# A change to a kernel

A Trainium2 kernel in raw Bass. Each change is traced through the code before it is run; then its result is given, and at the end why.

## The inputs

From the reference program:

~~~python
D_MODEL = 2048
BATCH = 1
SEQ = 256
DEPTH = 1
MIX_WIDTH = D_MODEL
ATTN_WIDTH = MIX_WIDTH // 2
CONV_WIDTH = MIX_WIDTH - ATTN_WIDTH
N_HEADS = 8
HEAD_DIM = ATTN_WIDTH // N_HEADS
QK_DIM = HEAD_DIM // 2
CONV_K = 3
D_FF = ((8 * D_MODEL + 3 * 256 - 1) // (3 * 256)) * 256
N_BUCKETS = 32
MAX_DISTANCE = 128
Q_BLOCK = 128
NORM_EPS = 1e-6
SUBLN_EPS = 1e-5
IN_COLS = 3 * ATTN_WIDTH + 3 * CONV_WIDTH
N_META = 16
HEAD_DIM_2 = 64
RWKV_HEADS = 16
RWKV_WIDTH = RWKV_HEADS * HEAD_DIM_2
FOX_HEADS = 16
FOX_WIDTH = FOX_HEADS * HEAD_DIM_2
DECAY_LORA = 96
AAA_LORA = 96
GATE_LORA = 256
D_FF_2 = -(-8 * D_MODEL // (3 * 256)) * 256
RMS_EPS = 1e-6
GN_EPS = 64e-5
ATTN_SCALE = HEAD_DIM_2 ** -0.5
RWKV_SPLITS = (RWKV_WIDTH, 2 * RWKV_WIDTH, 3 * RWKV_WIDTH,
               3 * RWKV_WIDTH + DECAY_LORA, 3 * RWKV_WIDTH + DECAY_LORA + AAA_LORA)
RWKV_COLS = 3 * RWKV_WIDTH + DECAY_LORA + AAA_LORA + GATE_LORA
FOX_SPLITS = (FOX_WIDTH, 2 * FOX_WIDTH, 3 * FOX_WIDTH)
def setup_inputs(seed=0):
    out = dict(first_inputs(seed))
    for name, value in second_inputs(seed + 1).items():
        if name != "x":
            out[name + "_2"] = value
    return out
def setup_inputs(seed=0):
    import zlib
    import numpy as np
    out = dict(_drawn_inputs(seed))
    spreads = {}
    factors = {'lambda_q1': 3.548,
     'lambda_q2': 56.63,
     'norm1_g_2': 2.999,
     'rwkv_w2_2': 8.0,
     'rwkv_a0_2': 7.363,
     'rwkv_k_k_2': 64.0,
     'rwkv_k_a_2': 5.288,
     'rwkv_gn_w_2': 30.381,
     'rwkv_gn_b_2': 64.0,
     'fox_q_norm_g_2': 8.0,
     'fox_k_norm_g_2': 8.0,
     'norm2_g_2': 8.0}
    for name, (base, spread) in spreads.items():
        noise = np.random.default_rng([zlib.crc32(name.encode()), seed]).standard_normal(out[name].shape)
        drawn = base * np.exp(spread * noise) if base else spread * noise
        out[name] = __import__('jax').numpy.asarray(drawn.astype(out[name].dtype))
    for name, factor in factors.items():
        out[name] = (out[name] * factor).astype(out[name].dtype)
    return out
~~~

## The kernel

This version passes the check below. Parts that the changes do not touch are left out, as marked.

~~~python
import itertools
import math
from contextlib import ExitStack
import numpy as np
import concourse.bass as bass
from concourse import mybir
P = 128
D = 2048
SEQ = 256
META = 16
TOK = META + SEQ
KT = D // P
FF = 5632
FT = FF // P
HEADS = 8
# ... lines 16 to 20 left out
CT = 1024 // P
LANES = 16
# ... lines 23 to 27 left out
GATE0 = RWKV_COLS + 3 * 1024 + LANES
# ... lines 29 to 34 left out
MASKED = -1e30
# ... lines 36 to 41 left out
ALU = mybir.AluOpType
ACT = mybir.ActivationFunctionType
AX = mybir.AxisListType.X
def constants():
# ... lines 46 to 51 stand in the diff
    s, t = p[:, None], p[None, :]
    parts["gram_mask"] = np.concatenate([s < t, s <= t], axis=1)
    i, j = p[:, None] % BLOCK, np.arange(BLOCK)[None, :]
    parts["upper8"] = (i < j) & (i // 8 == j // 8)
# ... lines 56 to 59 left out
    parts["joins"] = np.concatenate(joins, axis=1)
    parts["ident_blocks"] = i == j
    parts["room"] = np.zeros((P, 640))
    parts["chunk_starts"] = np.ones((P, META + 2 * P + 3))
# ... lines 64 to 75 stand in the diff
    n = np.maximum(dist, 0)
    exact = BUCKETS // 2
    nf = np.maximum(n, exact).astype(np.float32)
    large = exact + (np.log(nf / np.float32(exact)) / np.float32(math.log(MAX_DIST / exact))
                     * np.float32(BUCKETS - exact)).astype(np.int32)
    bucket = np.where(n < exact, n, np.minimum(large, BUCKETS - 1))
    hot = np.zeros((P, dist.size))
    hot[bucket, np.arange(dist.size)] = 1
    parts["bucket_hot"] = hot
    parts["line_mask"] = np.tile(np.where(dist >= 0, 0.0, MASKED), (P, 1))
    at, out = {}, []
    n = 0
    for name, a in parts.items():
        at[name] = (n, n + a.shape[1])
        out.append(a.astype(np.float32))
        n += a.shape[1]
    return np.concatenate(out, axis=1), at
class Order:
    def __init__(self, sem, steps):
        self.sem, self.steps, self.next = sem, {s: n + 1 for n, s in enumerate(steps)}, 0
        assert len(self.steps) == len(steps)
    def did(self, step):
        self.next += 1
        assert self.steps[step] == self.next, (step, self.steps[step], self.next)
        return self.sem, 1
    def after(self, step):
        return self.sem, self.steps[step]
# ... lines 103 to 111 left out
def transformer_pair_kernel(nc, a, out, table_at):
    ctx = ExitStack()
    with ctx:
        sb = lambda name, shape, dt=F32: ctx.enter_context(nc.sbuf_tensor(name, shape, dt))
        sem = lambda name: ctx.enter_context(nc.semaphore(name))
# ... lines 117 to 119 left out
        act = sb("act", [P, 2, KT, TOK], F32R)
        act_hi, act_lo = act[:, 0], act[:, 1]
        res = sb("res", [P, KT, TOK])
        n_tab = max(e for n, (b, e) in table_at.items() if n not in ("bucket_hot", "line_mask"))
        tab = sb("tab", [P, n_tab])
        T = {n: tab[:, b:e] for n, (b, e) in table_at.items() if e <= n_tab}
# ... lines 126 to 128 left out
        ones = sb("ones", [P, P])
# ... lines 130 to 141 left out
        psum = ctx.enter_context(nc.psum_tensor("psum", [P, 8, 512], F32))
        def area(at, *shape):
            n = int(np.prod(shape))
            v = arena[:, at:at + n]
            if len(shape) == 2:
                v = v.rearrange("p (a b) -> p a b", b=shape[1])
            elif len(shape) == 3:
                v = v.rearrange("p (a b c) -> p a b c", b=shape[1], c=shape[2])
# ... lines 150 to 155 stand in the diff
                                        ACT.Copy)
        def root_hi(rows, n):
            nc.scalar.activation(root[0:LANES, 0:n], rows, ACT.Sqrt)
            return nc.scalar.activation(rows, rows, ACT.Sqrt)
        def root_lo(rows, n):
            return nc.vector.tensor_tensor(root[32:32 + LANES, 0:n], rows, root[0:LANES, 0:n].bitcast(F32),
# ... lines 162 to 171 left out
        X = slice(META, TOK)
# ... lines 173 to 190 left out
        full = range(0, KT, UNIT_K)
# ... lines 192 to 223 left out
        L["lora"].extra = [cols(w_in2, k, GATE0 - LANES, 0, 64) for k in full]
# ... lines 225 to 262 left out
        def unit_hi(lin, i, s, halves=range(2)):
# ... lines 264 to 269 left out
            for h in halves:
                nc.scalar.activation(w_hi[:, s % 2, 2 * h:2 * h + 2, 0:wd],
                                     w_raw[:, s % RAW, 2 * h:2 * h + 2, 0:wd],
                                     ACT.Copy).then_inc(hi_ready, 1)
# ... lines 274 to 293 left out
        def unit_mm(lin, i, s, tiles, k0, tok, start, stop, first_of_bank=None, back=3, bank_wait={},
# ... lines 295 to 297 left out
            def begin(m, place):
                if start and place is not None and place >= 0:
                    wait(pe, acc_free, lin.t0 + lin.tiles * i + place - back)
                    if m in bank_wait:
                        pe.wait_ge(*bank_wait[m])
# ... lines 303 to 374 left out
        def stream_pe(lin, tok, hooks={}, widths=(P,) * 4, ks=None, made=0, bank_wait={}, by_k=None,
# ... lines 376 to 379 left out
            def body(i):
                tok = R_TOK if r_tiles(lin, i) else all_tok
                ntok = 512 if lin in wide else tok.stop - tok.start
                for s in range(n):
# ... lines 384 to 388 left out
                    bank = first_bank(lin, i, g)
# ... lines 390 to 395 left out
                    unit_mm(lin, i, s, tiles, k0, tok, k == 0, k == size - 1, back=7 if apart else 3,
                            mid=mid.get((i, s) if isinstance(i, int) else None, {}),
                            bank_wait=bank_wait.get((i, s) if isinstance(i, int) else None, {}),
# ... lines 399 to 429 left out
        def side_hi(first, lin, u, n):
# ... lines 431 to 436 left out
            nc.scalar.activation(side_view(w_hi, u % 2, 4 * n, 4), side_view(w_raw, u % RAW, 4 * n, 4),
                                 ACT.Copy).then_inc(hi_ready if n % 2 else side_hi_ready, 1)
# ... lines 439 to 522 left out
        def down_act(lin, act_base):
            def body(i, slot):
# ... lines 525 to 530 left out
                nc.scalar.activation(act_hi[:, 4 * slot:4 * slot + 4, X], hid[:, bass.ds(4 * i, 4), :],
                                     ACT.Copy).then_inc(act_hi_ready, 1)
# ... lines 533 to 553 left out
        def rows_unit(slot, x0, banks, first, last, b_done, mid=None):
            pe = nc.tensor
            for b in range(2):
                half = slice(META + b * P, META + (b + 1) * P)
# ... lines 558 to 594 left out
        def rows_pe(lin, lo_base):
            pe = nc.tensor
            def body(i, slot):
# ... lines 598 to 600 left out
                for s in range(4):
# ... lines 602 to 606 left out
                    for b in range(2):
                        out_rows = psum[:, 2 * s + b, :]
                        half = slice(META + b * P, META + (b + 1) * P)
                        for k in range(UNIT_K):
                            w1, w0 = w_hi[:, s % 2, k], w_lo[:, s % 2, k]
                            x1, x0 = act_hi[:, 4 * slot + k, half], act_lo[:, 4 * slot + k, half]
# ... lines 613 to 657 left out
        SQ = area(14400, KT, TOK)
        sq_done, sums_done, mean_done, var_done, inv_done, rstd_done = (
            sem(n) for n in ("sq_done", "sums_done", "mean_done", "var_done", "inv_done", "rstd_done"))
        NORM = {n: q for q, n in enumerate(("pre", "fpre", "n1", "n2"))}
        sum_sq = sb("sum_sq", [P, TOK])
        def norm_inv(name, tok, bank=4):
            n = tok.stop - tok.start
            def f():
                nc.vector.wait_ge(mean_done, NORM[name] + 1)
                nc.vector.tensor_scalar(inv[:, tok], psum[:, bank, 0:n], 1.0 / D, RMS_EPS,
                                        ALU.mult, ALU.add).then_inc(var_done, 1)
                nc.vector.wait_ge(var_done, NORM[name] + 1)
                nc.vector.reciprocal(inv[:, tok], inv[:, tok]).then_inc(inv_done, 1)
            return f
        def norm_rstd(name, tok):
            def f():
                nc.scalar.wait_ge(inv_done, NORM[name] + 1)
                nc.scalar.activation(rstd[:, tok], inv[:, tok], ACT.Sqrt).then_inc(rstd_done, 1)
            return f
        ACT_BASE, LO_BASE, at, at_lo = {}, {}, 0, 0
        for n in ("w_in", "w_out", "ffn", "down", "rkv", "branch", "w_o", "ffn2", "down2"):
            ACT_BASE[n], LO_BASE[n] = at, at_lo
            at += L[n].iters if n.startswith("down") else KT
            at_lo += L[n].iters if n.startswith("down") else KT
# ... lines 682 to 693 left out
        def part_hi(name, src, k, tok, gain=None):
            if k % 4 == 0:
                parts_free(name, k)
            nc.scalar.activation(act_hi[:, k, tok], src, ACT.Copy,
# ... lines 698 to 720 left out
        n_part = area(3 * KT * SEQ + 3 * SEQ, 4, TOK)
        row_sq, row_sum, row_std = small[:, 24:32], small[:, 60:62], small[:, 62:64]
        NORM_BANK = 3
        (post_rows, post_sq, post_total, post_std, post_rstd, scaled_act, scaled_dve, post_turned,
         post_added, group_sq, group_half, group_sum) = (sem(n) for n in (
             "post_rows", "post_sq", "post_total", "post_std", "post_rstd", "scaled_by_act", "scaled_by_dve",
             "post_turned", "post_added", "group_sq", "group_half", "group_sum"))
        class GroupNorm:
            def __init__(self, nth, tok, squares=None, parts=None, bank=4):
                self.nth, self.tok, self.bank = nth, tok, bank
                self.squares, self.parts = (SQ, n_part) if squares is None else (squares, parts)
            def group_square(self, g):
                nc.scalar.activation(self.squares[:, 4 * g:4 * g + 4, 0:self.tok.stop - self.tok.start],
# ... lines 734 to 751 stand in the diff
                self.q, self.lin, self.gain = q, lin, gain
                self.nxt, self.gain_next, self.tok, self.norm = nxt, gain_next, tok, norm
            def rows(self, g, b):
                return psum[:, post_banks(g)[b], :]
# ... lines 756 to 775 left out
            def scale_act(self, g, b):
                nc.scalar.wait_ge(post_rstd, 2 * self.q + b + 1)
                nc.scalar.activation(f_rows[:, b, UNIT_C * g:UNIT_C * (g + 1)], self.rows(g, b), ACT.Copy,
# ... lines 779 to 784 left out
            def turned(self, k):
                bank = (7, 0, 1, 2, 3, 0, 1, 2)[k // 2] - (k == 1)
                return psum[:, bank, SEQ * (k % 2):SEQ * (k % 2) + SEQ]
            def turn(self, *ks):
                pe, q = nc.tensor, self.q
                for k in ks:
# ... lines 791 to 799 left out
                    for b in range(2):
                        mm = pe.transpose(self.turned(k)[:, b * P:(b + 1) * P],
                                          f_rows[:, b, k * P:(k + 1) * P], ident)
                    mm.then_inc(post_turned, 1)
            def pe_hooks(self):
                return {0: [lambda: self.turn(*range(6))], 1: [lambda: self.turn(*range(6, 12))],
                        2: [lambda: self.turn(*range(12, KT))]}
            def add(self, k):
                nc.vector.wait_ge(post_turned, 16 * self.q + (k + 1 if k < 2 else k // 2 * 2 + 2))
                nc.vector.scalar_tensor_tensor(out=res[:, k, X], in0=self.turned(k), scalar=self.gain(k),
                                               in1=res[:, k, X], op0=ALU.mult, op1=ALU.add) \
                    .then_inc(post_added, 1)
            def hi(self, *ks):
                for k in ks:
                    nc.scalar.wait_ge(post_added, 16 * self.q + k + 1)
                    part_hi(self.nxt, res[:, k, self.tok], k, self.tok, self.gain_next(k))
            def lo(self, k):
                part_lo(self.nxt, res[:, k, self.tok], k, self.tok, self.gain_next(k))
            def act_end(self):
                half = lambda s, h: unit_hi(L[self.nxt], 0, s, [h])
# ... lines 820 to 831 left out
                half(1, 0)
                self.hi(4)
                half(1, 1)
                self.hi(5, 6, 7)
                half(2, 0)
                self.hi(8)
                half(2, 1)
# ... lines 839 to 841 left out
                half(3, 0)
                self.hi(12)
                half(3, 1)
# ... lines 845 to 853 left out
            def dve_end(self):
# ... lines 855 to 863 left out
                for k in range(1, KT):
# ... lines 865 to 872 left out
                self.lo(KT - 1)
            def norm_inv(self):
                norm_inv(self.norm, self.tok, NORM_BANK)()
                nc.vector.wait_ge(rstd_done, NORM[self.norm] + 1)
            def bank_wait(self):
                return {NORM_BANK: (var_done, NORM[self.norm] + 1)}
        x_in = area(0, 2, D)
        meta_in = area(2 * D, D)
        line_tab = area(3 * D, 2, SEQ + P - 1)
        rows_in = area(3 * D + 800, 2, P)
        bias_in = area(3 * D + 800 + 256, HEADS)
        s_x = [sem(f"x_loaded{g}") for g in range(4)]
        s_meta, s_ident, s_tab, s_line, s_lam = (
            sem(n) for n in ("meta_loaded", "ident_loaded", "tables_loaded", "line_tables_loaded",
                             "lambda_loaded"))
        s_rows = [sem("rows_loaded0"), sem("rows_loaded1")]
# ... lines 889 to 900 stand in the diff
        ROWS = ([("norm_mix_pre", 0, G_PRE), ("norm_mix_post", 0, G_POST), ("norm_ffn_pre", 0, G_FPRE),
                 ("norm_ffn_post", 0, G_FPOST), ("conv_norm_gain", 0, G_CONV), ("conv_w", 0, W_CONV),
                 ("subln_gain", 0, G_SUBLN)]
                + [("norm1_g_2", 1, G_N1), ("norm2_g_2", 1, G_N2), ("rwkv_a0_2", 1, V_A0),
                   ("rwkv_k_k_2", 1, V_KK), ("rwkv_k_a_2", 1, V_KA), ("rwkv_r_k_2", 1, V_RK),
# ... lines 906 to 912 stand in the diff
                c = slice(512 * g, 512 * g + 512)
                sp.dma_start(x_in[:, :, c], x[:, :, c]).then_inc(s_x[g], 16)
            lin = L["w_in"]
            quarter(0)
            quarter(1)
            for u in range(4):
                sp.dma_start(w_raw[:, u], lin.units[u](0)).then_inc(raw_ready[u], 16)
# ... lines 920 to 922 left out
        def rows_load(eng, group):
            eng.wait_ge(cleared, 1)
            n = 0
            for name, g, r in ROWS:
# ... lines 927 to 937 left out
                eng.dma_start(rows_in[r:r + v.shape[0], g, 0:v.shape[1]], v).then_inc(s_rows[g], 16)
# ... lines 939 to 942 left out
            for r, c0, rows_n, width in ((MU_RKV, 0, 24, P), (MU_W, 3072, 1, LORA),
                                         (MU_A, 3072 + LORA, 1, LORA), (MU_G, 3072 + 2 * LORA, 2, P)):
                eng.dma_start(rows_in[r:r + rows_n, 1, 0:width],
# ... lines 946 to 948 left out
            for r, name in ((G_FQ, "fox_q_norm_g_2"), (G_FK, "fox_k_norm_g_2")):
                for h in range(2):
                    eng.dma_start(rows_in[r:r + 1, 1, h * RHD:(h + 1) * RHD], a[name]) \
                        .then_inc(s_rows[1], 16)
                    n += 1
            return n
        ROWS0 = sum(g == 0 for name, g, r in ROWS)
# ... lines 956 to 961 stand in the diff
            sp.dma_start(bias_in[0:BUCKETS, :], a["rel_bias"]).then_inc(s_line, 16)
            for n, name in enumerate(("lambda_q1", "lambda_k1", "lambda_q2", "lambda_k2")):
                sp.dma_start(lam_in[:, n, :], a[name].broadcast_to([P, QK])).then_inc(s_lam, 16)
        lines = area(3 * D + 800 + 256 + 8, HEADS, SEQ + P - 1)
        def start_pe_x(g):
# ... lines 967 to 973 stand in the diff
                if g:
# ... lines 975 to 983 stand in the diff
                pe.transpose(psum[:, 0, 0:P], rows_in[:, 0], ident).then_inc(*start_pe.did("vec0"))
        def start_pe_vec1():
            pe = nc.tensor
            pe.wait_ge(s_tab, 16)
# ... lines 988 to 993 stand in the diff
                pe.wait_ge(*start_dve.after("bias_parts"))
                pe.wait_ge(acc_free, L["w_in"].t0 + 8)
            for h in (2 * n, 2 * n + 1):
                if h >= 2:
                    pe.wait_ge(*start_dve.after(("line", h - 2)))
                pe.matmul(psum[:, 6 + h % 2, 0:SEQ + P], bias_r[:, h:h + 1].broadcast_to([2 * BUCKETS, P]),
                          hot_r, start=True, stop=True) \
                    .then_inc(*start_pe.did(("line", h)))
        def start_act_x(g):
# ... lines 1003 to 1009 stand in the diff
            for k in range(4 * g, 4 * g + 4):
                if k % 2 == 0:
                    s.wait_ge(*start_dve.after(("x", k)))
                else:
                    s.wait_ge(*start_act.after(("x", k)))
                part_hi("w_in", res[:, k, X], k, X, va(G_PRE + k))
                if k in (0, 3):
                    unit_hi(L["w_in"], 0, 0, [k // 3])
        def start_act_lambda():
            nc.scalar.wait_ge(*start_dve.after("l_sum"))
            nc.scalar.activation(lam[:, 2:4], lam[:, 0:2], ACT.Exp).then_inc(*start_act.did("exp_lambda"))
        def start_dve_clear():
            v = nc.vector
            v.memset(rows_in, 0.0).then_inc(cleared, 1)
            v.memset(ones[:, :], 1.0)
            v.memset(lam[:, 7:8], RMS_EPS)
        def start_dve_x(g):
# ... lines 1027 to 1033 stand in the diff
            for k in range(4 * g, 4 * g + 4):
                part_lo("w_in", res[:, k, X], k, X, va(G_PRE + k))
                if k in (0, 3):
                    unit_lo(L["w_in"], 0, 0, [k // 3])
        def start_dve_vec1():
# ... lines 1039 to 1044 stand in the diff
            v.wait_ge(*start_dve.after("l_mul"))
            v.tensor_reduce(lam[:, 0:2], lam_in[:, 0::2], AX, ALU.add) \
                .then_inc(*start_dve.did("l_sum"))
            v.tensor_scalar(lam[:, 5:6], va(G_SUBLN), 1.0 - LAMBDA_INIT, None, ALU.mult) \
                .then_inc(*start_dve.did("subln"))
# ... lines 1050 to 1054 left out
            v.tensor_copy(bias_r[0:BUCKETS, :], bias_in[0:BUCKETS, :]).then_inc(*start_dve.did("bias_hi"))
            v.wait_ge(*start_dve.after("bias_hi"))
            v.tensor_tensor(bias_r[BUCKETS:2 * BUCKETS, :], bias_in[0:BUCKETS, :],
                            bias_r[0:BUCKETS].bitcast(F32), ALU.subtract) \
                .then_inc(*start_dve.did("bias_parts"))
# ... lines 1060 to 1071 left out
        q_t, k_t, v_t, gb_t, gc_t, hc_t = (proj[:, CT * n:CT * (n + 1)] for n in range(6))
# ... lines 1073 to 1077 left out
        H = HEADS
# ... lines 1079 to 1081 left out
        for i in range(H + 2):
            at_pe_steps += [("scores", i)] * (i < H) + [("o", i - 2)] * (i >= 2) + [("wt", i - 1)] * (1 <= i <= H)
            at_act_steps += [("o", i - 2), ("osq", i - 2)] * (i >= 2) + [("wt", i - 1)] * (1 <= i <= H)
            at_act_steps += [("exp", i)] * (i < H)
            if i < H:
# ... lines 1087 to 1089 left out
        at_pe_steps += ["osum"] + [("spread", h) for h in range(H)] + ["csum"]
# ... lines 1091 to 1096 left out
        at_pe = Order(sem("attn_pe"), at_pe_steps)
        at_act = Order(sem("attn_act"), at_act_steps)
        at_dve = Order(sem("attn_dve"), at_dve_steps)
        conv_z = sem("conv_z")
        mx, sums, rs = small[:, 0:8], small[:, 8:16], small[:, 16:24]
        rows_sm = small2[0:H, 0:SEQ]
        CONV_DST = [gc_t, hc_t, gb_t]
        n_side_conv = L["conv"].iters
        def mixer_pe(side):
            pe = nc.tensor
            pe.wait_ge(*start_dve.after(("line", H - 1)))
            side(4)
            pe.wait_ge(proj_done, L["w_in"].iters)
            for n in range(4):
                for j in range(4):
                    b, h = divmod(4 * n + j, H)
                    mm = pe.transpose(psum[:, n, j * P:(j + 1) * P], v_t[:, h, b * P:(b + 1) * P], ident)
                mm.then_inc(*at_pe.did(("v", n)))
            side(2)
            for i in range(H + 2):
                if i < H:
# ... lines 1118 to 1121 left out
                    for b in range(2):
                        for c in range(2):
                            r = slice(c * QK, (c + 1) * QK)
                            n = P * (b + 1)
                            mm = pe.matmul(psum[:, 2 * (i % 2) + c, P * b:P * b + n],
                                           q_t[r, i, b * P:(b + 1) * P], k_t[r, i, 0:n],
# ... lines 1128 to 1140 left out
                if 1 <= i <= H:
# ... lines 1142 to 1145 left out
                    pe.transpose(wt[:, 0:P], w[:, 0:P], ident)
                    pe.transpose(wt[:, P:2 * P], w[:, P:2 * P], ident)
                    pe.transpose(wt[:, 2 * P:3 * P], w[:, 2 * P:3 * P], ident) \
                        .then_inc(*at_pe.did(("wt", h)))
# ... lines 1150 to 1156 stand in the diff
            pe.wait_ge(*at_act.after("orstd"))
            for h in range(H):
                if h >= 4:
                    pe.wait_ge(*at_dve.after(("a", h - 4)))
                pe.matmul(psum[:, 2 + h % 4, 0:SEQ], ident[0:H, h:h + 1].broadcast_to([H, P]),
# ... lines 1162 to 1165 left out
        def mixer_conv_sum():
            pe = nc.tensor
            for j in (0, 2, 4, 6, 7):
# ... lines 1169 to 1172 left out
                mm = pe.matmul(psum[:, 5, 0:SEQ], ones[:, :], gc_t[:, j], start=j == 0, stop=j == CT - 1)
            mm.then_inc(*at_pe.did("csum"))
        def mixer_act(side):
            s = nc.scalar
            side(4)
            for n in range(4):
                s.wait_ge(*at_pe.after(("v", n)))
                s.activation(v_tok[:, n // 2, (n % 2) * 512:(n % 2 + 1) * 512], psum[:, n, :],
                             ACT.Copy).then_inc(*at_act.did(("v", n)))
            side(2)
            for i in range(H + 2):
                if i >= 2:
                    h = i - 2
                    s.wait_ge(*at_pe.after(("o", h)))
                    s.activation(q_t[:, h], psum[:, 5, 0:SEQ], ACT.Copy) \
                        .then_inc(*at_act.did(("o", h)))
                    s.activation(k_t[:, h], psum[:, 5, 0:SEQ], ACT.Square) \
                        .then_inc(*at_act.did(("osq", h)))
                if 1 <= i <= H:
                    h = i - 1
                    s.wait_ge(*at_pe.after(("wt", h)))
                    s.activation(wt_buf[:, h % 2], psum[:, 4, 0:384], ACT.Copy) \
                        .then_inc(*at_act.did(("wt", h)))
                if i < H:
# ... lines 1197 to 1208 left out
                side({0: 7, H - 1: 9, H: 6, H + 1: 4}.get(i, 13))
            table(ACT.Sqrt)
            for j in range(CT):
                s.wait_ge(conv_z, j + 1)
                s.activation(gc_t[:, j], hc_t[:, j], ACT.Copy, scale=va(W_CONV + 2 * CT + j)) \
# ... lines 1214 to 1222 left out
            def c_hi(j):
                s.wait_ge(*at_dve.after(("c", j)))
                s.activation(act_hi[:, CT + j, X], hc_t[:, j], ACT.Copy).then_inc(act_hi_ready, 1)
# ... lines 1226 to 1228 left out
            for j in range(CT):
# ... lines 1230 to 1232 left out
                s.activation(act_hi[:, j, X], v_t[:, j], ACT.Copy).then_inc(act_hi_ready, 1)
# ... lines 1234 to 1242 left out
        def mixer_dve(side):
            v = nc.vector
            side(6)
            for i in range(H + 1):
                if i < H:
# ... lines 1248 to 1293 left out
                    side({0: 6, H - 1: 8}.get(i, 12))
# ... lines 1295 to 1374 left out
        def part_lo_n(name, src, k, nth):
            nc.vector.wait_ge(act_hi_ready, ACT_BASE[name] + nth + 1)
# ... lines 1377 to 1418 left out
        def place(*shape):
            nonlocal at0
            v = area(at0, *shape)
            at0 += int(np.prod(shape))
# ... lines 1423 to 1452 left out
        rows_kk = small2[0:LANES]
# ... lines 1454 to 1489 left out
        rd, ra, rp = (Order(sem(n), s) for n, s in (("rwkv_dve", rw_dve_steps), ("rwkv_act", rw_act_steps),
# ... lines 1491 to 1506 left out
        def rwkv_pool():
# ... lines 1508 to 1524 left out
            g.dma_start(f_bias[32:32 + LANES, :], a["fox_f_bias_2"].rearrange("a h -> h a")) \
                .then_inc(fox_bias_loaded, 16)
            g.wait_ge(post_added, 2 * KT)
# ... lines 1528 to 1549 left out
        def blocks_of(bank, nq):
            return psum[:, bank, 0:BLOCK * nq].rearrange("p (q t) -> p q t", q=nq)
        PRO_SLOTS, STEP_SLOTS = 20, 31
        def rwkv_pe(side):
            pe = nc.tensor
# ... lines 1555 to 1561 stand in the diff
                else:
                    mm.then_inc(kk_used, 1)
            def front(j):
                b = j % 2
# ... lines 1566 to 1579 left out
            for j in range(8):
                side(4)
                pe.wait_ge(*rd.after(("rk", j)))
                pe.matmul(psum[:, 0, 0:TOK], T["head_sum"], diff[:, 0], start=True, stop=True) \
# ... lines 1584 to 1587 left out
                for n, src in enumerate((bh[:, c1], kh[:, c1], zt(16 + j)[:, c1], zt(16 + j)[:, PIECES[2]])):
                    pe.transpose(psum[:, 1, n * P:(n + 1) * P], src, ident)
                hs = [slice(h * RHD, (h + 1) * RHD) for h in range(2)]
                for n, src in enumerate((bh[:, 0:META], kh[:, 0:META], zt(16 + j)[:, 0:META])):
                    for h in range(2):
                        mm = pe.matmul(psum[mh[h], 2, n * RHD:(n + 1) * RHD], src[hs[h]],
                                       ident[hs[h], hs[h]], start=True, stop=True)
# ... lines 1595 to 1623 left out
                def product(bank, l, r_, step, nq=5):
                    for q in range(nq):
                        for b in range(4 if q < 4 else 2):
                            mm = pe.matmul(psum[rows32(b), bank, cols32(q)], l[rows32(b), q], r_[rows32(b), q],
# ... lines 1628 to 1748 left out
                side(2 if j < 7 else 1)
                pe.wait_ge(*rd.after(("ys", j)))
                pe.matmul(psum[:, 3, 0:SEQ], T["head_center"], ys, start=True, stop=True) \
                    .then_inc(*rp.did(("yc", j)))
# ... lines 1753 to 1759 stand in the diff
            pe.wait_ge(*rd.after("ylo"))
            for j in range(8):
                b, g2 = j % 2, gate_w[j % 4]
                pe.wait_ge(loaded_g2[j % 4], 16 * (j // 4 + 1))
# ... lines 1764 to 1776 left out
        def shifted(n):
# ... lines 1778 to 1783 left out
            nc.scalar.activation(shifts[n % 3][0:rows], z[0:rows, n, 0:TOK], ACT.Copy,
# ... lines 1785 to 1799 left out
        def lerps(f, i, s):
            some = lambda ns: [lambda n=n: f(n) for n in ns]
            t = 4 * (i - 1)
            at = lambda s: s if i == 6 else (i, s)
            return {at(s): some(range(t, t + 3)), at(4): some([t + 3])}
# ... lines 1805 to 1809 left out
        def rwkv_act(side):
# ... lines 1811 to 1835 left out
            for j in range(8):
# ... lines 1837 to 1845 left out
                def decay(dst, at, sign):
                    scale = sign * DECAY_SCALE
                    s.activation(dst[:, 0:META], ld_meta[:, at:at + META], ACT.Exp, scale=scale)
                    s.activation(dst[:, META:TOK].rearrange("p (c t) -> p c t", c=2),
                                 ld_chunks[:, :, at:at + P], ACT.Exp, scale=scale)
# ... lines 1851 to 1861 left out
                s.activation(toks.rearrange("p a b -> p (a b)"), psum[:, 1, :], ACT.Copy)
                for h in range(2):
                    ins = s.activation(tokm[mh[h]].rearrange("p a b -> p (a b)"),
                                       psum[mh[h], 2, 0:3 * RHD], ACT.Copy)
                ins.then_inc(*ra.did(("toks", j)))
                side(6)
                def copy(dst, src):
                    return s.activation(dst, src, ACT.Copy)
                def evac(step, of, dst, bank, nq=5):
                    s.wait_ge(*of)
                    copy(dst, blocks_of(bank, nq)).then_inc(*ra.did((step, j)))
# ... lines 1873 to 2168 left out
        fd, fa, fp = (Order(sem(n), s) for n, s in (("fox_dve", fd_steps), ("fox_act", fa_steps),
# ... lines 2170 to 2190 left out
        def fox_dve(side):
# ... lines 2192 to 2211 left out
            ins.then_inc(*fd.did("zeros"))
            v.wait_ge(*fd.after("zeros"))
            v.memset(qn[0][C_ROW[0]:C_ROW[0] + 1], 1.0)
            v.memset(qn[1][C_ROW[1]:C_ROW[1] + 1], 1.0).then_inc(*fd.did("ones"))
# ... lines 2216 to 2272 left out
        def fox_pool():
            g = nc.gpsimd
            g.wait_ge(*fd.after("ones"))
# ... lines 2276 to 2287 left out
        def fox_act(side):
# ... lines 2289 to 2311 left out
            def weights(j):
                s.wait_ge(*fp.after(("wt", j)))
                s.activation(fwt, psum[:, 0:2, 0:384], ACT.Copy)
                s.activation(fwm[0:META], psum[0:META, 3, :].rearrange("p (h t) -> p h t", h=2),
                             ACT.Copy).then_inc(*fa.did(("wt", j)))
            def outs(j):
                s.wait_ge(*fp.after(("o", j)))
                s.activation(fq[:, j, X], psum[:, 2, 0:SEQ], ACT.Copy).then_inc(*fa.did(("o", j)))
# ... lines 2320 to 2351 left out
        def fox_pe(side):
# ... lines 2353 to 2373 left out
            for j in range(8):
                for n, rows in enumerate((slice(0, 32), qk_rows[1])):
                    at = 14 - 2 * j
# ... lines 2377 to 2460 left out
        merged = area(FOX_AT + 8 * TOK, KT, SEQ)
# ... lines 2462 to 2482 left out
        def branch_evac(i, g):
# ... lines 2484 to 2486 left out
            for m in range(4):
# ... lines 2488 to 2491 left out
                v.tensor_tensor(dst, psum[:, b:b + 1, 0:SEQ], gate_tiles[KT * g + 4 * i + m], ALU.mult) \
# ... lines 2493 to 2497 left out
        def add_evac(i, g):
            lin, v = L["w_o"], nc.vector
            for m in range(4):
                wait_tile(lin, i, g, m)
                t, b = res[:, bass.ds(4 * i + m, 1), X], first_bank(lin, i, g) + m
                v.tensor_tensor(t, psum[:, b:b + 1, 0:SEQ], t, ALU.add).then_inc(acc_free, 1)
        y_out = area(14400, 2, D)
        res_blocks = area(14400, KT, SEQ)
# ... lines 2506 to 2508 left out
        def block_turn(g):
            c = slice(4 * g, 4 * g + 4)
            for k in range(4 * g, 4 * g + 4):
                ins = nc.vector.transpose(res_blocks[:, k], res[:, k, X])
            ins.then_inc(blocks_done, 1)
        def blocks_store():
            nc.gpsimd.wait_ge(blocks_done, 4)
            rows_at = res_dram.rearrange("(c i) (k a j) -> a i k c j", i=BLOCK, k=KT, j=BLOCK)
            for q in range(4):
                part = res_blocks[BLOCK * q:BLOCK * (q + 1)].rearrange("p k (c j) -> p k c j", j=BLOCK)
                for k in range(KT):
                    nc.gpsimd.dma_start(rows_at[q][:, k], part[:, k]).then_inc(blocks_out, 16)
        def rows_load_back():
            nc.gpsimd.wait_ge(blocks_out, 16 * 4 * KT)
# ... lines 2523 to 2537 left out
        PRE_BANK = 7
        pre = GroupNorm(0, X, bank=PRE_BANK)
        LAST_MEAN = 3
        last_norm = GroupNorm(3, X, area(6144, KT, SEQ), area(6144 + KT * SEQ, 4, SEQ), LAST_MEAN)
# ... lines 2542 to 2548 left out
        def _(sp):
# ... lines 2550 to 2565 left out
        def _(pe):
            start_pe_x(0)
            start_pe_x(1)
            stream_pe(L["w_in"], X, both(
# ... lines 2570 to 2576 stand in the diff
            rows_out_pe(L["w_out"], parts_wait("w_out"), mixer_conv_sum)
            stream_pe(L["ffn"], X, p.pe_hooks(), by_k=LO_BASE["ffn"], mid={(0, 4): {2: p.group_mean}},
                      bank_wait={(0, 4): p.bank_wait()})
            p = posts[1]
            down_pe(L["down"], LO_BASE["down"])
            stream_pe(L["rkv"], ALL, p.pe_hooks(), by_k=LO_BASE["rkv"], mid={(1, 0): {2: p.group_mean}},
                      bank_wait={(1, 0): p.bank_wait()})
# ... lines 2584 to 2590 left out
            stream_pe(L["ffn2"], X, both(parts_wait("ffn2"), {4: [last_norm.group_mean]}),
                      bank_wait={(0, 4): {LAST_MEAN: (var_done, NORM["n2"] + 1)}})
            rows_pe(L["down2"], LO_BASE["down2"])
        @block.scalar
        def _(act):
            rows_load(act, 0)
            start_act_x(0)
            stream_act(L["w_in"], {1: [lambda: start_act_x(1)],
                                   2: [lambda: pre.group_square(0), lambda: pre.group_square(1),
                                       lambda: start_act_x(2)],
                                   3: [lambda: start_act_x(3)],
                                   4: [lambda: pre.group_square(2), lambda: pre.group_square(3)],
                                   (1, 2): [norm_rstd("pre", X), start_act_lambda]}, made=1)
# ... lines 2604 to 2629 left out
            for k in range(KT):
# ... lines 2631 to 2636 left out
            for k in range(KT):
# ... lines 2638 to 2641 left out
                part_hi("ffn2", res[:, k, X], k, X, vb(G_N2 + k))
# ... lines 2643 to 2647 left out
        def _(v):
# ... lines 2649 to 2651 left out
            def to_proj(i, g):
                if isinstance(i, int) and i == 0:
                    unit_lo(lin, 1, 1)
                    start_dve_vec1()
                    norm_inv("pre", X, PRE_BANK)()
                    v.wait_ge(rstd_done, NORM["pre"] + 1)
# ... lines 2658 to 2662 left out
            stream_dve(lin, to_proj, both(
                {1: [lambda: start_dve_x(1)],
                 2: [lambda: pre.group_part(0), lambda: start_dve_x(2), lambda: pre.group_part(1)],
                 3: [lambda: start_dve_x(3)],
                 4: [lambda: pre.group_part(2), lambda: pre.group_part(3)]},
                {at: [lambda n=n: start_dve_lines(n)] for n, at in enumerate(((2, 2), (2, 3), (2, 4), (3, 1)))}),
# ... lines 2669 to 2706 left out
            for k in range(8, KT):
# ... lines 2708 to 2714 left out
            for k in range(8, KT):
# ... lines 2716 to 2726 left out
            def ffn2_take(i, g):
                if isinstance(i, int) and i == 0 and g == 0:
                    unit_lo(L["ffn2"], 0, 5)
                    norm_inv("n2", X, LAST_MEAN)()
                    v.wait_ge(rstd_done, NORM["n2"] + 1)
# ... lines 2732 to 2777 left out
~~~

## The check

Each version is built for the chip and then run in the instruction-level simulator with its race detector on. The run must end, and the outputs must be finite and agree with the reference within bounds. A version can fail by a data race, a semaphore race, a deadlock, NaN or inf, wrong values, a read of memory that it has not written, or a refusal by the build. The simulator fills memory that was never written with NaN and refuses most reads of bytes that still belong to an earlier tile.

## Change 1, to the kernel above

~~~diff
--- before.py
+++ after.py
@@ -46,6 +46,12 @@
     p = np.arange(P)
     parts = {}
     parts["ident"] = np.eye(P)
+    sel = np.zeros((P, 46))
+    sel[:64, 14], sel[64:, 15] = 1, 1
+    parts["half_to_row"] = sel
+    sel = np.zeros((P, 15))
+    sel[:, 7] = 1
+    parts["tile_to_row"] = sel
     half = (p[:, None] // RHD) == (p[None, :] // RHD)
     parts["head_sum"] = half.astype(float)
     parts["head_center"] = np.eye(P) - half / RHD
@@ -64,12 +70,6 @@
     parts["chunk_starts"][:, [0, META + 1, META + P + 2]] = 0
     k = np.arange(TOK)[None, :]
     parts["fox_mask"] = np.where(k <= P + META + p[:, None], 0.0, MASKED)
-    sel = np.zeros((P, 46))
-    sel[:64, 14], sel[64:, 15] = 1, 1
-    parts["half_to_row"] = sel
-    sel = np.zeros((P, 15))
-    sel[:, 7] = 1
-    parts["tile_to_row"] = sel
     c = np.arange(LANES)[None, :]
     parts["lanes"] = (p[:, None] == c) | (p[:, None] == 32 + c)
     dist = 255 - np.arange(SEQ + P - 1)
@@ -150,6 +150,9 @@
             return v
         line_dram = nc.dram_tensor("bias_lines", [HEADS, P, SEQ + P], F32, kind="Internal").ap()
         ident = T["ident"]
+        def sum_into(name, row):
+            at = table_at[name][0] + row
+            return tab[:, at:at + P]
         def pick_lanes(j):
             return nc.scalar.activation(pick[:, :].rearrange("p (h n) -> p h n", h=2),
                                         T["lanes"][0:48, 2 * j:2 * j + 2].unsqueeze(2).broadcast_to([48, 2, RHD]),
@@ -734,18 +737,24 @@
                                      res[:, 4 * g:4 * g + 4, self.tok], ACT.Square).then_inc(group_sq, 1)
             def group_part(self, g):
                 n, v = self.tok.stop - self.tok.start, nc.vector
+                half = lambda q: self.squares[:, 4 * q:4 * q + 2, 0:n]
                 v.wait_ge(group_sq, 4 * self.nth + g + 1)
-                one, two = self.squares[:, 4 * g:4 * g + 2, 0:n], self.squares[:, 4 * g + 2:4 * g + 4, 0:n]
-                v.tensor_tensor(one, one, two, ALU.add).then_inc(group_half, 1)
+                v.tensor_tensor(half(g), half(g), self.squares[:, 4 * g + 2:4 * g + 4, 0:n], ALU.add) \
+                    .then_inc(group_half, 1)
                 v.wait_ge(group_half, 4 * self.nth + g + 1)
-                v.tensor_tensor(self.parts[:, g, 0:n], one[:, 0], one[:, 1], ALU.add).then_inc(group_sum, 1)
+                if g > 0:
+                    if g > 1:
+                        v.wait_ge(group_sum, 4 * self.nth + g - 1)
+                    v.tensor_tensor(half(0), half(0), half(g), ALU.add).then_inc(group_sum, 1)
+                if g == 3:
+                    v.wait_ge(group_sum, 4 * self.nth + 3)
+                    v.tensor_tensor(self.parts[:, 0, 0:n], half(0)[:, 0], half(0)[:, 1], ALU.add) \
+                        .then_inc(group_sum, 1)
             def group_mean(self):
                 n = self.tok.stop - self.tok.start
-                for g in range(4):
-                    nc.tensor.wait_ge(group_sum, 4 * self.nth + g + 1)
-                    mm = nc.tensor.matmul(psum[:, self.bank, 0:n], ones[:, :], self.parts[:, g, 0:n],
-                                          start=g == 0, stop=g == 3)
-                mm.then_inc(mean_done, 1)
+                nc.tensor.wait_ge(group_sum, 4 * self.nth + 4)
+                nc.tensor.matmul(psum[:, self.bank, 0:n], ones[:, :], self.parts[:, 0, 0:n],
+                                 start=True, stop=True).then_inc(mean_done, 1)
         class Post(GroupNorm):
             def __init__(self, q, lin, gain, nxt, gain_next, tok, norm):
                 GroupNorm.__init__(self, q + 1, tok, bank=NORM_BANK)
@@ -889,12 +898,12 @@
         cleared = sem("cleared")
         x_of = lambda g: [("x", k) for k in range(4 * g, 4 * g + 4)]
         line_of = lambda n: [("line", 2 * n), ("line", 2 * n + 1)]
-        start_pe = Order(sem("start_pe"), x_of(0) + ["vec0"] + x_of(1) + x_of(2) + x_of(3) + ["vec1"]
+        start_pe = Order(sem("start_pe"), x_of(0) + ["vec0"] + x_of(1) + x_of(2) + x_of(3) + ["vec1", "meta"]
                          + [("line", h) for h in range(HEADS)])
         start_act = Order(sem("start_act"), [("x", k) for k in range(1, KT, 2)]
                           + ["exp_lambda"])
         start_dve = Order(sem("start_dve"), x_of(0)[::2] + ["vec"] + x_of(1)[::2] + x_of(2)[::2]
-                          + x_of(3)[::2] + ["vec1", "l_mul", "l_sum", "subln", "bias_hi", "bias_parts"]
+                          + x_of(3)[::2] + ["vec1", "meta", "l_mul", "l_sum", "subln", "bias_hi", "bias_parts"]
                           + line_of(0) + line_of(1) + ["lambda"] + line_of(2) + line_of(3))
         proj_done = sem("proj_done")
         lines_out, bias_loaded = sem("lines_out"), [sem("bias_loaded0"), sem("bias_loaded1")]
@@ -906,7 +915,6 @@
                    ("rwkv_gn_w_2", 1, V_GNW), ("rwkv_gn_b_2", 1, V_GNB)])
         def start_sp():
             sp = nc.sync
-            sp.dma_start(meta_in[0:META], a["meta_tokens_2"]).then_inc(s_meta, 16)
             sp.dma_start(tab[:, 0:P], a["tables"][:, 0:P]).then_inc(s_ident, 16)
             x = a["x"][0].rearrange("(t p) d -> p t d", p=P)
             def quarter(g):
@@ -956,6 +964,7 @@
         ROWS1 = len(ROWS) - ROWS0 + 8
         def start_sp_late():
             sp = nc.sync
+            sp.dma_start(meta_in[0:META], a["meta_tokens_2"]).then_inc(s_meta, 16)
             sp.dma_start(tab[:, P:], a["tables"][:, P:n_tab]).then_inc(s_tab, 16)
             sp.dma_start(line_tab, a["line_tables"].rearrange("p (a n) -> p a n", a=2)) \
                 .then_inc(s_line, 16)
@@ -967,7 +976,6 @@
             pe = nc.tensor
             if g == 0:
                 pe.wait_ge(s_ident, 16)
-                pe.wait_ge(s_meta, 16)
             pe.wait_ge(s_x[g], 16)
             for m in range(4):
                 k = 4 * g + m
@@ -975,9 +983,8 @@
                     o = start_act if m % 2 else start_dve
                     pe.wait_ge(*o.after(("x", k - 4)))
                 c = slice(k * P, (k + 1) * P)
-                pe.transpose(psum[:, 4 + m, 0:META], meta_in[0:META, c], ident[0:META, 0:META])
-                pe.transpose(psum[:, 4 + m, META:META + P], x_in[:, 0, c], ident)
-                pe.transpose(psum[:, 4 + m, META + P:TOK], x_in[:, 1, c], ident) \
+                pe.transpose(psum[:, 4 + m, 0:P], x_in[:, 0, c], ident)
+                pe.transpose(psum[:, 4 + m, P:SEQ], x_in[:, 1, c], ident) \
                     .then_inc(*start_pe.did(("x", k)))
             if g == 0:
                 pe.wait_ge(s_rows[0], 16 * ROWS0)
@@ -988,6 +995,11 @@
             pe.wait_ge(s_rows[1], 16 * ROWS1)
             pe.wait_ge(*start_dve.after(("x", 14)))
             pe.transpose(psum[:, 6, 0:P], rows_in[:, 1], ident).then_inc(*start_pe.did("vec1"))
+            pe.wait_ge(s_meta, 16)
+            for k in range(KT):
+                mm = pe.transpose(psum[:, 6, P + META * k:P + META * (k + 1)], meta_in[0:META, k * P:(k + 1) * P],
+                                  ident[0:META, 0:META])
+            mm.then_inc(*start_pe.did("meta"))
         def start_pe_lines(n):
             pe = nc.tensor
             if n == 0:
@@ -1003,7 +1015,7 @@
             s = nc.scalar
             for k in (4 * g + 1, 4 * g + 3):
                 s.wait_ge(*start_pe.after(("x", k)))
-                s.activation(res[:, k], psum[:, 4 + k % 4, 0:TOK], ACT.Copy) \
+                s.activation(res[:, k, X], psum[:, 4 + k % 4, 0:SEQ], ACT.Copy) \
                     .then_inc(*start_act.did(("x", k)))
             if g == 0:
                 s.wait_ge(*start_dve.after("vec"))
@@ -1027,7 +1039,7 @@
             v = nc.vector
             for k in (4 * g, 4 * g + 2):
                 v.wait_ge(*start_pe.after(("x", k)))
-                v.tensor_copy(res[:, k], psum[:, 4 + k % 4, 0:TOK]).then_inc(*start_dve.did(("x", k)))
+                v.tensor_copy(res[:, k, X], psum[:, 4 + k % 4, 0:SEQ]).then_inc(*start_dve.did(("x", k)))
             if g == 0:
                 v.wait_ge(*start_pe.after("vec0"))
                 v.tensor_copy(vec[:, 0], psum[:, 0, 0:P]).then_inc(*start_dve.did("vec"))
@@ -1039,6 +1051,9 @@
             v = nc.vector
             v.wait_ge(*start_pe.after("vec1"))
             v.tensor_copy(vec[:, 1], psum[:, 6, 0:P]).then_inc(*start_dve.did("vec1"))
+            v.wait_ge(*start_pe.after("meta"))
+            v.tensor_copy(res[:, :, 0:META], psum[:, 6, P:P + KT * META].rearrange("p (k t) -> p k t", t=META)) \
+                .then_inc(*start_dve.did("meta"))
             v.wait_ge(s_lam, 64)
             v.tensor_tensor(lam_in[:, 0::2], lam_in[:, 0::2], lam_in[:, 1::2], ALU.mult) \
                 .then_inc(*start_dve.did("l_mul"))
@@ -1150,7 +1165,7 @@
                 side({0: 12, H - 1: 14, H: 6, H + 1: 4}.get(i, 18))
             pe.wait_ge(*at_act.after(("osq", H - 1)))
             for h in range(H):
-                mm = pe.matmul(psum[0:H, 1, 0:SEQ], T["tile_to_row"][:, 7 - h:15 - h], k_t[:, h],
+                mm = pe.matmul(psum[:, 1, 0:SEQ], sum_into("tile_to_row", 7 - h), k_t[:, h],
                                start=h == 0, stop=h == H - 1)
             mm.then_inc(*at_pe.did("osum"))
             side(8)
@@ -1555,7 +1570,7 @@
             for j in range(8):
                 side(2)
                 pe.wait_ge(*ra.after(("kksq", j)))
-                mm = pe.matmul(psum[0:LANES, 0, 0:TOK], T["half_to_row"][:, 14 - 2 * j:30 - 2 * j],
+                mm = pe.matmul(psum[:, 0, 0:TOK], sum_into("half_to_row", 14 - 2 * j),
                                diff[:, j % 2], start=j == 0, stop=j == 7)
                 if j == 7:
                     mm.then_inc(*rp.did("kksum"))
@@ -1753,7 +1768,7 @@
             side(8)
             pe.wait_ge(*ra.after("ysq"))
             for j in range(8):
-                mm = pe.matmul(psum[0:LANES, 0, 0:SEQ], T["half_to_row"][:, 14 - 2 * j:30 - 2 * j],
+                mm = pe.matmul(psum[:, 0, 0:SEQ], sum_into("half_to_row", 14 - 2 * j),
                                y_sq[:, j], start=j == 0, stop=j == 7)
             mm.then_inc(*rp.did("ysum"))
             side(8)
@@ -2570,7 +2585,7 @@
                 {1: [lambda: start_pe_x(2)], 2: [lambda: start_pe_x(3)]},
                 {4: [pre.group_mean, start_pe_vec1]},
                 {(2, n + 1): [lambda n=n: start_pe_lines(n)] for n in range(4)}),
-                bank_wait={(1, 0): {2: start_dve.after("vec1"), 3: (var_done, NORM["pre"] + 1)}},
+                bank_wait={(1, 0): {2: start_dve.after("meta"), 3: (var_done, NORM["pre"] + 1)}},
                 by_k=LO_BASE["w_in"])
             mixer_pe(beside(side_pe((L["conv"], lambda t: X))))
             p = posts[0]
~~~

### Trace

1. The hunks, in the diff's order.
   - `constants`: `half_to_row` (46 columns) and `tile_to_row` (15) move to directly behind `ident`.
   - `sum_into(name, row)`: new, a 128-column window of `tab`.
   - `group_part`/`group_mean`: partial sums fold in place into `half(0)` of `squares`; one matmul from `parts[:, 0]`; semaphores `group_half`, `group_sum`, `mean_done`.
   - `start_pe`, `start_dve`: new step "meta" after "vec1".
   - `start_sp`/`start_sp_late`: the `meta_in` load moves late, semaphore `s_meta`.
   - `start_pe_x`: META transposes removed, x now at columns 0:256 of banks 4 to 7, `s_meta` wait removed.
   - `start_pe_vec1`: sixteen META transposes into bank 6, columns 128:384.
   - `start_act_x`, `start_dve_x`: evacuate only `res[:, k, X]`.
   - `start_dve_vec1`: copies bank 6, columns 128:384, to `res[:, :, 0:META]`.
   - `osum` (bank 1), `kksum` and `ysum` (bank 0): output on 128 partitions.
   - w_in `bank_wait` tile 2: "vec1" becomes "meta".

2. Table windows. `ident` is 0:128, `half_to_row` 128:174, `tile_to_row` 174:189, and `head_sum` follows at 189:317. `sum_into("half_to_row", 14 - 2j)` starts at 142 for j = 0 and 128 for j = 7, so it ends at most at 270. `sum_into("tile_to_row", 7 - h)` starts at 181 for h = 0 and 174 for h = 7, ending at most at 309. Every column is initialised table data, loaded by the DMA into `tab[:, P:]` behind `s_tab`, which PE awaits in `start_pe_vec1`. Output row m takes window column m, so rows 0:16 (or 0:8) take the same selectors as before: for j = 3, row 6 takes column 14 and row 7 column 15. Later rows hold finite unrelated sums. The printed row views are `rows_sm = small2[0:H, ...]` and `rows_kk = small2[0:LANES]`, so the useful rows are unchanged.

3. Do the wider outputs meet another engine in quadrants 1 to 3? For `osum`, the wait on ("osq", 7) follows the ACT steps of head 7, and the bank 1 scores were last written for i = 6, whose exp precedes that in `at_act`. For `kksum` and `ysum` in bank 0, the evacuation lines of the preceding users are left out. Those earlier users already had to be clear of quadrant 0, but the other quadrants cannot be proved from the printed lines. No printed access conflicts.

4. The fold, with nth = 0. g = 0: `group_half` reaches 1 and is awaited; no `group_sum`. g = 1: `group_half` 2 is awaited, then half(0) += half(1) gives `group_sum` 1. g = 2: waits `group_sum` ≥ 1, gives 2. g = 3: waits ≥ 2, gives 3, waits ≥ 3, and writes `parts[:, 0]`, giving 4. PE waits for 4. For nth = 1 the base is 4 and the numbers repeat as 5, 6, 7, 8. Each in-place read follows a wait on its writer, which the Trainium skill demands for same-engine VectorE read-after-write. The sum covers all sixteen k blocks once: four pairs per group are added down to two slices, then to one.

5. Can the next norm overwrite `squares` or `parts` early? The final read of half(0) raises `group_sum`, PE waits on it, then `mean_done` and `inv_done` chain back to ACT. `parts[:, 0]` is rewritten by DVE only after its own `mean_done` wait in `norm_inv`. The chain closes this.

6. META data path. `meta_in` is arena 4096:6144, apart from `x_in` at 0:4096. PE waits `s_meta` ≥ 16 from its single DMA before reading. `res[:, :, 0:META]` is written on DVE at "meta", before "l_mul" and "l_sum"; ACT waits "l_sum" for `exp_lambda`, so its later META reads are ordered. The start path through `part_hi` and `part_lo` uses X only. No unwritten read appears.

7. Order counters. PE emits "vec1", "meta", then the lines; DVE emits "vec1", "meta", "l_mul". Both match the new lists, and `did` asserts hold. No cycle arises: the META transposes need only `s_meta`, which SP issues without a printed wait on this path.

8. Bank 6. Shape: vec1 fills 0:128, META k = 0 fills 128:144, k = 7 fills 240:256, k = 15 fills 368:384, inside 512 words. Question: is the VectorE read of vec1 ordered with the META writes? PE runs `pe.transpose(psum[:, 6, 0:P], rows_in[:, 1], ident).then_inc(*start_pe.did("vec1"))`, then only `pe.wait_ge(s_meta, 16)`, then sixteen transposes into bank 6. DVE runs `v.wait_ge(*start_pe.after("vec1"))` and `v.tensor_copy(vec[:, 1], psum[:, 6, 0:P])`. PE's next instruction does not wait for `start_dve.after("vec1")`.

9. Does `s_meta` or another wait separate them by accident? `meta_in` is loaded on SP before the `tab` load and says nothing of DVE progress. The wait on ("x", 14) precedes "vec1" in DVE order. DVE's wait is released as soon as vec1 lands, exactly when PE goes on to META. The columns are disjoint (0:128 against 128:384), but the Trainium skill's PSUM page states that a TensorE write and a VectorE read of one bank × 32-partition quadrant at once collide even at disjoint columns. Both accesses span all 128 partitions, so all four quadrants are shared.

10. Does the kernel treat banks that way elsewhere? `add` waits `k // 2 * 2 + 2`, that is, for both transposes of a shared bank before reading either half. The `wt` transposes signal only on the third. The new vec1 read has no such cover. The `bank_wait` on "meta" guards only the later w_in tile against the second copy, not the META transposes against the first copy.

11. Weighing. The fold, the windows, the META data and the counters close. The one fault found is the unordered pair in bank 6: the VectorE copy of vec1 and the TensorE META transposes. It occurs in the start phase, ahead of any consequence in values, and both sides are released by the same event. The forecast is a report of a PSUM bank conflict by the race detector.

Verdict before the run: it fails with a data race (chance of passing: 12 in 100).

### Result

The version failed with a data race.

~~~text
PsumBankConflict: PSUM bank conflict (core 0): DVE READ(psum) and the earlier PE WRITE(psum) both use PSUM bank 6, partitions 0-31, and nothing orders them: the earlier instruction is PE instruction #179 and engine DVE is only synchronized with PE instructions through #163.
Prior Instruction I-977 :  PE Matmult out=[dt.float32@psum_set+3440:[[4096, 128], [1, 16]]] in=[dt.float32@tab_set:[[2032, 16], [1, 16]], dt.float32@arena_set+6016:[[19500, 16], [1, 128]]] start_tensor_calc=True stop_tensor_calc=True is_transpose=True tile_size=(32, 128) tile_position=(0, 0)  update:S[start_pe]++1
Current Instruction I-17742 : DVE TensorCopy wait:S[start_pe]>=18 out=[dt.float32@vec_set+128:[[256, 128], [1, 128]]] in=[dt.float32@psum_set+3072:[[4096, 128], [1, 128]]]  update:S[start_dve]++1
~~~

## Trying a fix

Steps 8 and 9 found it: DVE's bank 6 read at `S[start_pe]>=18` is synchronized through PE #163, "vec1"; #179, sixteen later, is the k = 15 META transpose (3440 = 3072 + 368). Both bank 6 copies must follow "meta"; delaying DVE adds no PE dependency.

~~~diff
--- before.py
+++ after.py
@@ -1050,7 +1050,6 @@
         def start_dve_vec1():
             v = nc.vector
-            v.wait_ge(*start_pe.after("vec1"))
+            v.wait_ge(*start_pe.after("meta"))
             v.tensor_copy(vec[:, 1], psum[:, 6, 0:P]).then_inc(*start_dve.did("vec1"))
-            v.wait_ge(*start_pe.after("meta"))
             v.tensor_copy(res[:, :, 0:META], psum[:, 6, P:P + KT * META].rearrange("p (k t) -> p k t", t=META)) \
                 .then_inc(*start_dve.did("meta"))
~~~

DVE now waits for `start_pe` 19, so all seventeen transposes into bank 6 precede both copies, and the w_in tile still waits for the later copy. The order lists and counts stay unchanged. PE reaches "meta" needing only `s_meta` beyond its former waits, so no cycle appears. The remaining risk is a hidden fault in the wider `osum`, `kksum` or `ysum` outputs, whose neighbouring bank users are partly left out. Chance of passing: 84 in 100.

The patched version passed the check.

The run confirms that with both copies behind "meta" the bank conflict is gone and no other fault shows in the simulator; the patched version was not run on a chip. The patch cures the fault and gives up only the chance for the vec1 copy to run before the META transposes finish. "Both bank 6 copies must follow "meta"" is too strong: PE could instead wait for the vec1 copy before those transposes.

## Why change 1 failed

The deciding rule is on the Trainium skill's PSUM page: a TensorE write and a VectorE read in one bank and quadrant at once collide, disjoint columns included.

In the original kernel no META transposes followed vec1 here. PE's later bank 6 work waited on `start_dve.after("bias_parts")` or the `bank_wait` on "vec1".

On a chip an actual overlap raises `PSUM_COLLISION` and gives wrong reads; that is not run here.

The trace in hindsight. The forecast was right. Steps 8 and 9 decided it.

Step 4, "four pairs per group": a group has four slices, so two pairs.

Step 9, "exactly when PE goes on to META", and step 11, "both sides are released by the same event": DVE's wait is for the vec1 increment, while PE's is for `s_meta` >= 16 and does not wait for vec1 to land.

Step 10, "guards only the later w_in tile against the second copy": that count lies beyond "vec1", so it covers both copies.

Step 3 left quadrants 1 to 3 open for want of the left-out lines; its "already had to be clear of quadrant 0" holds, since the original wrote these sums in that quadrant and passed. The pass settles for the simulator its doubt about the wider outputs, which the patched version leaves unchanged.

To carry over. When a change adds TensorE writes to a PSUM bank behind an existing signal, check that every VectorE or ScalarE access to the same bank and quadrants, read or write, is ordered before or after the new writes, even at disjoint columns. A reader released by the older signal is not ordered with them by that signal.
